# A change to a kernel

A Trainium2 kernel in Tile. Each change is traced through the code before it is run; then its result is given, and at the end why.

## The inputs

From the reference program:

~~~python
D_MODEL = 1024
BATCH = 1
SEQ = 1024
DEPTH = 1
MIX_WIDTH = D_MODEL
PLE_DIM = 256
DA_WIDTH = MIX_WIDTH // 2
DA_HEADS = 4
DA_V_DIM = DA_WIDTH // DA_HEADS
DA_HEAD_DIM = DA_V_DIM // 2
ROT_DIM = DA_HEAD_DIM // 4
ROPE_THETA = 500000.0
Q_BLOCK = 128
HG_WIDTH = MIX_WIDTH - DA_WIDTH
HG_HEADS = 4
HG_KEY_DIM = HG_WIDTH // HG_HEADS
HG_VAL_DIM = HG_WIDTH // HG_HEADS
CHUNK = 64
D_FF = 2816
CONV_WIDTH = 3
EPS = 1e-6
IN_SPLIT_SIZES = (
    DA_HEADS * 2 * DA_HEAD_DIM,
    DA_HEADS * 2 * DA_HEAD_DIM,
    DA_HEADS * DA_V_DIM,
    HG_HEADS * HG_KEY_DIM,
    HG_HEADS * HG_KEY_DIM,
    HG_HEADS * HG_KEY_DIM,
    HG_HEADS * HG_VAL_DIM,
    HG_HEADS * HG_VAL_DIM,
)
IN_COLS = sum(IN_SPLIT_SIZES)
IN_SPLIT_POINTS = tuple(int(c) for c in np.cumsum(IN_SPLIT_SIZES)[:-1])
kernel_name = "hybrid_diffattn_hgrn2_convglu_encoder"
_drawn_inputs = setup_inputs
def setup_inputs(seed: int = 0) -> dict:
    key = jax.random.key(seed)
    ks = jax.random.split(key, 24)
    f32 = jnp.float32
    def nrm(k, shape, scale):
        return jax.random.normal(k, shape, f32) * scale
    def gain(k, shape):
        return 1.0 + 0.05 * jax.random.normal(k, shape, f32)
    x = nrm(ks[0], (BATCH, SEQ, D_MODEL), 1.0)
    p = nrm(ks[1], (DEPTH, BATCH, SEQ, PLE_DIM), 1.0)
    offsets = jax.random.randint(ks[2], (BATCH, 1), 0, 1024, dtype=jnp.int32)
    positions = offsets + jnp.arange(SEQ, dtype=jnp.int32)[None, :]
    return {
        "x": x,
        "p": p,
        "positions": positions,
        "norm_mix_g": gain(ks[3], (DEPTH, D_MODEL)),
        "w_in": nrm(ks[4], (DEPTH, D_MODEL, IN_COLS), D_MODEL ** -0.5),
        "lam_q1": nrm(ks[5], (DEPTH, DA_HEAD_DIM), 0.1),
        "lam_k1": nrm(ks[6], (DEPTH, DA_HEAD_DIM), 0.1),
        "lam_q2": nrm(ks[7], (DEPTH, DA_HEAD_DIM), 0.1),
        "lam_k2": nrm(ks[8], (DEPTH, DA_HEAD_DIM), 0.1),
        "da_subln_g": gain(ks[9], (DEPTH, DA_V_DIM)),
        "hg_lb_gamma": gain(ks[10], (2, DEPTH + 1, HG_HEADS * HG_KEY_DIM)),
        "hg_norm_g": gain(ks[11], (DEPTH, HG_VAL_DIM)),
        "w_out": nrm(ks[12], (DEPTH, MIX_WIDTH, D_MODEL), MIX_WIDTH ** -0.5),
        "norm_ffn_g": gain(ks[13], (DEPTH, D_MODEL)),
        "w_ffn_gate": nrm(ks[14], (DEPTH, D_MODEL, D_FF), D_MODEL ** -0.5),
        "w_ffn_up": nrm(ks[15], (DEPTH, D_MODEL, D_FF), D_MODEL ** -0.5),
        "ffn_conv_w": nrm(ks[16], (DEPTH, CONV_WIDTH, D_FF), CONV_WIDTH ** -0.5),
        "ffn_conv_b": nrm(ks[17], (DEPTH, D_FF), 0.02),
        "w_ffn_down": nrm(ks[18], (DEPTH, D_FF, D_MODEL), D_FF ** -0.5),
        "norm_ple_g": gain(ks[19], (DEPTH, D_MODEL)),
        "w_ple": nrm(ks[20], (DEPTH, PLE_DIM, D_MODEL), PLE_DIM ** -0.5),
        "w_ple_gate": nrm(ks[21], (DEPTH, D_MODEL, D_MODEL), D_MODEL ** -0.5),
        "final_norm_g": gain(ks[22], (D_MODEL,)),
    }
def setup_inputs(seed=0):
    import zlib
    import numpy as np
    out = dict(_drawn_inputs(seed))
    spreads = {}
    factors = {'lam_q1': 64.0,
     'lam_k2': 3.056,
     'hg_lb_gamma': 3.796,
     'hg_norm_g': 2.912,
     'ffn_conv_b': 6.298,
     'norm_ple_g': 24.345,
     'da_subln_g': 2.764}
    for name, (base, spread) in spreads.items():
        noise = np.random.default_rng([zlib.crc32(name.encode()), seed]).standard_normal(out[name].shape)
        drawn = base * np.exp(spread * noise) if base else spread * noise
        out[name] = jnp.asarray(drawn.astype(out[name].dtype))
    for name, factor in factors.items():
        out[name] = (out[name] * factor).astype(out[name].dtype)
    return out
~~~

## The kernel

This version passes the check below. Parts that the changes do not touch are left out, as marked.

~~~python
from contextlib import ExitStack, nullcontext
import numpy as np
import concourse.bass as bass
from concourse import mybir
F32 = mybir.dt.float32
F32R = mybir.dt.float32r
I32 = mybir.dt.int32
U8 = mybir.dt.uint8
AF = mybir.ActivationFunctionType
ALU = mybir.AluOpType
AX = mybir.AxisListType
PSUM = bass.MemoryType.PSUM
P = 128
S = 1024
D = 1024
NS = S // P
EPS = 1e-6
LAMBDA_INIT = 0.2
TAIL = "tail"
BLOCKS = ("a11", "a12", "a22", "s3", "s1", "s4", "s2", "a21")
SYNC = mybir.DependencyInfo(mybir.DependencyClass.Sync, mybir.DependencyReason.DATA)
D_FF = 2816
NF = D_FF // P
MAGIC = 12582912.0
SPILLED = (0, 1, 2, 4, 5, 6)
_PI_DIGITS = "3.14159265358979323846264338327950288419716939937510582097494459230781640628620899"
def _turn_parts(scale):
    from decimal import Decimal, getcontext
    getcontext().prec = 70
    c = Decimal(scale) / (2 * Decimal(_PI_DIGITS))
    c -= int(c)
    c1 = round(c * 2**13)
    r = c - Decimal(c1) / 2**13
    c2 = round(r * 2**26)
    r -= Decimal(c2) / 2**26
    return c1 / 2.0**13, c2 / 2.0**26, float(np.float32(float(r)))
def _constants():
# ... lines 38 to 41 left out
    cst[:, 128:] = inv_freq[None, :]
    msk = np.zeros((P, 8, P), np.float32)
    i = np.arange(P)
    for l in range(7):
        b = i >> l
        msk[:, l, :] = ((b[:, None] >> 1) == (b[None, :] >> 1)) & (b[:, None] != b[None, :])
    msk[:, 7, :] = np.eye(P, dtype=np.float32)
    return cst, msk
def vw(ap, dims, off=0):
    return bass.AP(ap.tensor, ap.offset + off, [list(ap.ap[0])] + [list(d) for d in dims])
def f32(ap):
    return ap.bitcast(F32)
class Net:
    def __init__(self, ctx, tc, t):
# ... lines 56 to 59 left out
        g = self.g = ctx.enter_context(tc.tile_pool(name="g", bufs=1))
        self.psD = ctx.enter_context(tc.tile_pool(name="psD", bufs=2, space=PSUM))
        self.psB = ctx.enter_context(tc.tile_pool(name="psB", bufs=2, space=PSUM))
        self.psE = ctx.enter_context(tc.tile_pool(name="psE", bufs=4, space=PSUM))
        self.psS = ctx.enter_context(tc.tile_pool(name="psS", bufs=2, space=PSUM))
        self.pool_d = ctx.enter_context(tc.tile_pool(name="d", bufs=9))
        self.pool_w = ctx.enter_context(tc.tile_pool(name="w", bufs=6))
        self.pool_raw = ctx.enter_context(tc.tile_pool(name="raw", bufs=3))
        self.pool_c = ctx.enter_context(tc.tile_pool(name="c", bufs=15))
        self.pool_s = ctx.enter_context(tc.tile_pool(name="s", bufs=4))
        pool_dram = ctx.enter_context(tc.tile_pool(name="dram", bufs=1, space=bass.MemoryType.DRAM))
        self.xd = [pool_dram.tile([P, D], F32, name=f"xd{i}") for i in range(NS)]
        self.od = [pool_dram.tile([P, S], F32, name=f"od{i}") for i in range(8)]
        self.ed = [pool_dram.tile([P, D], F32, name=f"ed{i}") for i in range(NS)]
        self.md = [pool_dram.tile([P, 8, 512], F32, name=f"md{i}") for i in range(NF // 2)]
    def n(self, s):
        self.uid += 1
        return f"{s}{self.uid}"
    def d(self, shape, dt=F32, name="d"):
        return self.pool_d.tile([P] + shape, dt, tag="d", name=self.n(name))
    def w(self, shape, name="w"):
        return self.pool_w.tile([P] + shape, F32R, tag="w", name=self.n(name))
    def raw(self, shape):
        return self.pool_raw.tile([P] + shape, F32, tag="raw", name=self.n("raw"))
    def full(self, pool, tag, shape, dt, name, **kw):
        t = pool.tile([P, 1024], dt, tag=tag, name=self.n(name), **kw)
        n = int(np.prod(shape))
        if n < 1024:
            t = t[:, 0:n]
        if len(shape) == 1:
            return t
        d = "abcdef"[:len(shape)]
        return t.rearrange("p (%s) -> p %s" % (" ".join(d), " ".join(d)), **dict(zip(d, shape)))
    def c(self, shape, dt=F32, name="c"):
        return self.full(self.pool_c, "c", shape, dt, name)
    def c2(self, shape, dt=F32, name="e"):
        return self.full(self.pool_c2, "c2", shape, dt, name)
    def small(self, k, tag="sm", dt=F32, bufs=4):
        return self.pool_s.tile([P, k], dt, tag=f"{tag}{k}", name=self.n(tag), bufs=bufs)
    def D(self):
        return self.psD.tile([P, 512], F32, tag="D", name=self.n("D"))
    def B(self):
        return self.psB.tile([P, 1024], F32, tag="B", name=self.n("B"))
    def Sm(self):
        return self.psS.tile([P, 512], F32, tag="S", name=self.n("S"))
    def split(self, src, mk, lo_eng=None, hi_eng=None):
        nc = self.nc
        hi, lo = mk(), mk()
        self.split_into(hi, lo, src, lo_eng, hi_eng)
        return hi, lo
    def split_into(self, hi, lo, src, lo_eng=None, hi_eng=None):
        nc = self.nc
        if hi_eng is None:
            nc.scalar.activation(hi, src, AF.Copy)
        else:
            hi_eng.tensor_copy(hi, src)
        (lo_eng or nc.vector).tensor_tensor(out=lo, in0=src, in1=f32(hi), op=ALU.subtract)
    def mm3(self, out, terms, new=True):
        n = len(terms)
        for i, ((ah, al), (bh, bl)) in enumerate(terms):
            for j, (a, b) in enumerate(((ah, bh), (ah, bl), (al, bh))):
                m = self.nc.tensor.matmul(out, a, b, start=new and i == 0 and j == 0, stop=i == n - 1 and j == 2,
                                      skip_group_check=not new)
        return m.ins
    def store(self, out, in_):
        self.stores.append(self.nc.sync.dma_start(out=out, in_=in_).ins)
    def load(self, out, in_, free=False):
        n = self.lag
        with self.after(self.prev if self.prev is not None else self.stores[-n] if len(self.stores) >= n and not free else None):
            i = self.nc.sync.dma_start(out=out, in_=in_).ins
        self.loaded = i
        if self.serial:
            self.prev = i
    def after(self, i):
        return self.tc.issue_after(i) if i is not None else nullcontext()
# ... lines 135 to 148 left out
    def norm_tile(self, x, gb, tag, out=None, scratch=None):
        nc = self.nc
        xs = out if out is not None else self.c([1024])
        ssq = self.small(1, tag + "q")
        nc.scalar.activation(xs if scratch is None else scratch, x, AF.Square, accum_out=ssq)
        v = self.small(1, tag + "v")
        nc.vector.tensor_scalar(v, ssq, -0.5 / D, -0.5 * EPS, ALU.mult, ALU.add)
        r = self.rsq(v, 1, tag)
        nc.vector.scalar_tensor_tensor(xs, x, r, gb, ALU.mult, ALU.mult)
        return xs
    def new_hT(self):
        return [[[self.d([4, 512], F32R, "hT") for _ in range(2)] for _ in range(2)] for _ in range(2)]
    def put_hT(self, hT, xs, s):
        nc = self.nc
        half, o = s // 4, (s % 4) * 128
        for dg in range(2):
            ps = self.Sm()
            for j in range(4):
                k = dg * 4 + j
                nc.tensor.transpose(ps[:, j * 128:(j + 1) * 128], xs[:, k * 128:(k + 1) * 128], self.ident)
            hi, lo = hT[half][dg]
            pv = ps.rearrange("p (j s) -> p j s", j=4)
            self.split_into(hi[:, :, o:o + 128], lo[:, :, o:o + 128], pv)
    def hT_l(self, hT, k, s):
        hi, lo = hT[s // 4][k // 4]
        o = (s % 4) * 128
        return hi[:, k % 4, o:o + 128], lo[:, k % 4, o:o + 128]
    def hT_r(self, hT, k, half):
        hi, lo = hT[half][k // 4]
        return hi[:, k % 4, :], lo[:, k % 4, :]
    def setup(self):
        nc, t, g = self.nc, self.t, self.g
        cst = g.tile([P, 136], F32, name="cst")
        nc.scalar.dma_start(out=cst, in_=t["cst"])
        self.ident = cst[:, 0:128]
        self.invf = cst[:, 128:136]
        self.gb = self.gb_load("norm_mix_g")
        z = self.small(P, "warm", bufs=1)
        nc.gpsimd.memset(z, 0.0)
        ps = self.Sm()
        for _ in range(18):
            nc.tensor.matmul(ps[:, 0:128], z, z, start=True, stop=True)
    def setup2(self):
        nc, t, g = self.nc, self.t, self.g
        self.msk = g.tile([P, 8, P], U8, name="msk")
        mf = self.c([8, P])
        nc.sync.dma_start(out=mf, in_=t["msk"])
        nc.gpsimd.tensor_copy(self.msk, mf)
        st = self.c([P])
        nc.gpsimd.memset(st, 0.0)
        nc.sync.dma_start(out=st[0:66, :], in_=t["ffn_conv_w"].rearrange("o j (f p) -> (o j f) p", p=P))
        nc.sync.dma_start(out=st[66:88, :], in_=t["ffn_conv_b"].rearrange("o (f p) -> (o f) p", p=P))
# ... lines 201 to 204 left out
        ps = self.Sm()
        nc.tensor.transpose(ps[:, 0:128], st, self.ident)
        cols = self.cols = g.tile([P, P], F32, name="cols")
        nc.vector.tensor_copy(cols, ps[:, 0:128])
        self.cw = lambda j, f: cols[:, j * 22 + f: j * 22 + f + 1]
        self.cb = lambda f: cols[:, 66 + f: 67 + f]
        self.norm_g = cols[:, 105:106]
        self.ple_g = lambda k: cols[:, 106 + k:107 + k]
        self.subln = g.tile([P, 1], F32, name="subln")
        nc.vector.tensor_scalar(self.subln, cols[:, 104:105], 1.0 - LAMBDA_INIT, None, ALU.mult)
# ... lines 215 to 225 left out
        self.lb = g.tile([P, 2, 4], F32, name="lb")
        self.lb1 = g.tile([P, 2, 4], F32, name="lb1")
# ... lines 228 to 234 left out
        ls = self.small(2, "lam")
        nc.vector.tensor_reduce(ls, vw(lam, [[128, 2], [1, 64]]), AX.X, ALU.add)
        nc.scalar.activation(ls, ls, AF.Exp)
        self.nlam = g.tile([P, 1], F32, name="nlam")
        nc.vector.tensor_tensor(out=self.nlam, in0=ls[:, 1:2], in1=ls[:, 0:1], op=ALU.subtract)
        nc.vector.tensor_scalar(self.nlam, self.nlam, -LAMBDA_INIT, None, ALU.add)
    def setup_rotary(self):
# ... lines 242 to 245 left out
        pf = wk[:, 512:640]
        nc.gpsimd.memset(pf, 0.0)
        nc.sync.dma_start(out=pi[0:8, :], in_=t["positions"].rearrange("o (t p) -> (o t) p", p=P))
        v.tensor_copy(pf[0:8, :], pi[0:8, :])
        ps = self.Sm()
        nc.tensor.transpose(ps[:, 0:128], pf, self.ident)
        pos = wk[:, 640:648]
        v.tensor_copy(pos, ps[:, 0:8])
        cnt = [0]
        def T():
            cnt[0] += 64
            return wk[:, cnt[0] - 64:cnt[0]]
        def rnd(dst, src):
            v.tensor_scalar(dst, src, MAGIC, MAGIC, ALU.add, ALU.subtract)
        ang, a, r, acc, sml, q = T(), T(), T(), T(), T(), T()
        v.tensor_tensor(out=ang.rearrange("p (t f) -> p t f", t=8), in0=vw(pos, [[1, 8], [0, 8]]),
                        in1=vw(self.invf, [[0, 8], [1, 8]]), op=ALU.mult)
        inv2pi = float(np.float32(0.15915494309189535))
        first = True
# ... lines 265 to 285 left out
        for shift, nm in ((0.25, "cos16"), (0.0, "sin16")):
# ... lines 287 to 291 left out
            tab = g.tile([P, 8, 2, 8], F32, name=nm)
# ... lines 293 to 301 left out
        def load(n):
            for s in range(len(xts), min(n, NS)):
                xts.append(self.c2([1024], name="x"))
                self.load(out=xts[s], in_=x[0, s * P:(s + 1) * P, :])
# ... lines 306 to 315 left out
    def wcols(self, w, c0, n=128):
        hi, lo = self.w([8, n]), self.w([8, n])
        raw = self.raw([8, n])
        self.load(out=raw, in_=w[:, c0:c0 + n].rearrange("(k p) c -> p k c", p=P), free=True)
        self.split_into(hi, lo, raw, self.nc.gpsimd)
        return hi, lo
    def wpair(self, w, ca, cb, mk=None, first_eng=None):
        out = []
        for kg in range(2):
            mk = mk or (lambda: self.w([4, 256]))
            hi, lo = mk(), mk()
            raw = self.raw([4, 256])
            for j, c0 in enumerate((ca, cb)):
                self.load(out=raw[:, :, j * 128:(j + 1) * 128],
                                       in_=w[kg * 512:(kg + 1) * 512, c0:c0 + 128].rearrange("(k p) c -> p k c", p=P), free=True)
            self.split_into(hi, lo, raw, self.nc.gpsimd if kg or first_eng is None else first_eng)
            out += [(hi[:, k, :], lo[:, k, :]) for k in range(4)]
        return out
    def wrows(self, w, r0, c0, nk, mk=None, lo_eng=None):
        out = []
        for kp in range(0, nk, 2):
            mk = mk or (lambda: self.w([2, 512]))
            hi, lo = mk(), mk()
            raw = self.raw([2, 512])
            self.load(out=raw, in_=w[r0 + kp * P:r0 + (kp + 2) * P, c0:c0 + 512].rearrange("(k p) c -> p k c", p=P))
            self.split_into(hi, lo, raw, lo_eng or self.nc.gpsimd)
            out += [(hi[:, k, :], lo[:, k, :]) for k in range(2)]
        return out
    def hg_in(self, h, st):
        t = {}
        def cols(i, name):
            hi, lo = self.wcols(self.t["w_in"][0], 1536 + 512 * i + h * 128)
            yield
            dst = t[i] = self.c([1024], name=name)
            for half in range(2):
                ps = self.D()
                self.mm3(ps, [((hi[:, k, :], lo[:, k, :]), self.hT_r(self.hT, k, half)) for k in range(8)])
                self.nc.vector.tensor_copy(dst[:, half * 512:half * 512 + 512], ps)
                yield 5.2
            if i == 2:
                self.hg_gates(h, t, st)
        return [cols(0, "q"), cols(1, "F"), cols(2, "F")]
    def hg_gates(self, h, t, st):
        nc = self.nc
        q, F = t[0], [t[1], t[2]]
        K = [self.c([1024], name="K") for _ in range(2)]
        for z in range(2):
            nc.scalar.activation(K[z], F[z], AF.Sigmoid, scale=-1.0)
            nc.scalar.activation(F[z], F[z], AF.Sigmoid)
        for z in range(2):
            nc.vector.tensor_scalar(K[z], K[z], self.lb1[:, z, h:h + 1], None, ALU.mult)
            nc.vector.tensor_scalar(F[z], F[z], self.lb1[:, z, h:h + 1], self.lb[:, z, h:h + 1], ALU.mult, ALU.add)
        st.extend([K, F, q])
    def hg_in_v(self, h, st):
        nc, w, hT = self.nc, self.t["w_in"][0], self.hT
        wp = self.wpair(w, 3072 + h * 128, 3584 + h * 128)
        yield
        v, gs = self.c([8, 128], name="v"), self.c([8, 128], name="gs")
        for s2 in range(4):
            ps = self.D()
            for j in range(2):
                s = s2 * 2 + j
                self.mm3(ps[:, j * 256:(j + 1) * 256], [(self.hT_l(hT, k, s), wp[k]) for k in range(8)])
            pv = ps.rearrange("p (j z c) -> p j z c", j=2, z=2)
            o2 = slice(2 * s2, 2 * s2 + 2)
            nc.scalar.activation(v[:, o2, :], pv[:, :, 0, :], AF.Copy)
            nc.scalar.activation(gs[:, o2, :], pv[:, :, 1, :], AF.Copy)
            yield 5.2
        sg = self.c([8, 128], name="sg")
        nc.scalar.activation(sg, gs, AF.Sigmoid)
        nc.gpsimd.tensor_tensor(out=gs, in0=gs, in1=sg, op=ALU.mult)
        st.extend([v, gs])
    def squares(self, ps, x, y, n, off=False):
        for c in range(8):
            for b in range(128 // n):
                o = c * 128 + b * n
                t = o + (n if b == 0 else -n) if off else o
                self.nc.tensor.matmul(ps[b * n:(b + 1) * n, t:t + n], x[:, o:o + n], y(t, n), start=True, stop=True)
    def hgrn(self, h, st):
        nc = self.nc
        K, F, q = st[:3]
        kd = self.c2([1024], name="kd")
        nc.gpsimd.tensor_tensor(out=kd, in0=K[0], in1=K[1], op=ALU.add)
        Y = self.pool_d.tile([P, 2, 1024], F32, tag="Y", name=self.n("Y"), bufs=1)
        for z in range(2):
            nc.vector.tensor_tensor(out=Y[:, 1 - z, :], in0=F[z], in1=q, op=ALU.mult)
        A = self.c2([8, 128], name="A")
        ps = self.B()
        self.squares(ps, kd, lambda o, n: q[:, o:o + n], 64)
        pc = ps.rearrange("p (c t) -> p c t", c=8)
        for b in range(128 // 64):
            pb = slice(b * 64, b * 64 + 64)
            nc.vector.tensor_tensor(out=A[pb, :, pb], in0=pc[pb, :, pb],
                                    in1=vw(self.ident, [[0, 8], [1, 64]], b * 64)[pb], op=ALU.mult)
        yield 3.0
        for l in range(7):
            hh = 1 << l
            n = 1024 // hh
            nb = 512 // hh
            ps = self.B()
            X = self.c2([1024], name="X")
            for z in range(2):
                nc.scalar.activation(vw(X, [[2 * hh, nb], [1, hh]], z * hh), vw(K[z], [[2 * hh, nb], [1, hh]], z * hh),
                                     AF.Copy)
            if l < 6:
                self.squares(ps, X, lambda o, n: vw(Y, [[2 * hh, n // (2 * hh)], [1024 + hh, 2], [1, hh]], o), 64)
            else:
                self.squares(ps, X, lambda o, n: Y[:, o // 64 % 2, o:o + n], 64, True)
            kf = vw(K[0], [[2 * hh, nb], [1, hh]])
            nc.vector.tensor_tensor(out=kf, in0=kf, in1=vw(F[0], [[2, nb], [0, hh]], 1), op=ALU.mult)
            kb = vw(K[1], [[2 * hh, nb], [1, hh]], hh)
            nc.gpsimd.tensor_tensor(out=kb, in0=kb, in1=vw(F[1], [[2, nb], [0, hh]]), op=ALU.mult)
            yf = vw(Y, [[2 * hh, nb], [1, hh]], 1024 + hh)
            nc.vector.tensor_tensor(out=yf, in0=yf, in1=vw(F[0], [[2, nb], [0, hh]]), op=ALU.mult)
            yb = vw(Y, [[2 * hh, nb], [1, hh]])
            nc.vector.tensor_tensor(out=yb, in0=yb, in1=vw(F[1], [[2, nb], [0, hh]], 1), op=ALU.mult)
            for z in range(2):
                nc.gpsimd.tensor_tensor(out=F[z][:, 0:n // 2], in0=vw(F[z], [[2, n // 2]]),
                                        in1=vw(F[z], [[2, n // 2]], 1), op=ALU.mult)
            for b in range(2):
                pb, o = slice(b * 64, b * 64 + 64), (b if l < 6 else 1 - b) * 64
                to, frm = A[pb, :, o:o + 64], ps.rearrange("p (c t) -> p c t", c=8)[pb, :, o:o + 64]
                if l < 6:
                    nc.vector.copy_predicated(to, vw(self.msk, [[0, 8], [1, 64]], l * 128 + o)[pb], frm)
                else:
                    nc.vector.tensor_copy(to, frm)
            yield 4.0
        dec = self.small(16, "dec")
        for z in range(2):
            nc.vector.tensor_copy(dec[:, z * 8:z * 8 + 8], F[z][:, 0:8])
        yield "v"
        v, gs = st[3:]
        St, kvs = [self.c2([8, 128], name="St") for _ in range(2)], []
        for z in range(2):
            ps = self.B()
            KT = self.c2([8, 128], name="KT")
            for c in range(z, z + 7):
                nc.tensor.transpose(ps[:, c * 128:(c + 1) * 128], K[z][:, c * 128:(c + 1) * 128], self.ident)
            nc.scalar.activation(KT[:, z:z + 7, :],
                                 ps[:, z * 128:(z + 7) * 128].rearrange("p (c t) -> p c t", c=7), AF.Copy)
            kvs.append(self.B())
            for c in range(z, z + 7):
                nc.tensor.matmul(kvs[z][:, c * 128:(c + 1) * 128], KT[:, c, :], v[:, c, :], start=True, stop=True)
            yield 3.5
        for i in range(7):
            for z in range(2):
                c, to = (i, i + 1) if z == 0 else (7 - i, 6 - i)
                kvc = kvs[z][:, c * 128:(c + 1) * 128]
                if i == 0:
                    nc.vector.tensor_copy(St[z][:, to, :], kvc)
                else:
                    nc.vector.scalar_tensor_tensor(St[z][:, to, :], St[z][:, c, :], dec[:, z * 8 + c:z * 8 + c + 1],
                                                   kvc, ALU.mult, ALU.add)
        yield 4.0
        po = self.B()
        for c in range(8):
            sl = slice(c * 128, c * 128 + 128)
            nc.tensor.matmul(po[:, sl], A[:, c, :], v[:, c, :], start=True, stop=False)
            if c > 0:
                nc.tensor.matmul(po[:, sl], Y[:, 1, sl], St[0][:, c, :], start=False, stop=(c == 7))
            if c < 7:
                nc.tensor.matmul(po[:, sl], Y[:, 0, sl], St[1][:, c, :], start=False, stop=True)
        yield 5.0
        o = self.c2([8, 128], name="o")
        sq = self.c2([8, 128], name="sq")
        oT = self.oT[4 + h] = (self.c2 if 4 + h in SPILLED else self.c)([1024], name="oT")
        pov = po.rearrange("p (c t) -> p c t", c=8)
        halves = [slice(0, 4), slice(4, 8)]
        rs = []
        for hs in halves:
# ... lines 486 to 491 left out
        for i, hs in enumerate(halves):
            nc.vector.tensor_tensor(out=o[:, hs, :], in0=o[:, hs, :], in1=vw(rs[i], [[1, 4], [0, 128]]), op=ALU.mult)
        yield 8.0
        yield TAIL
        for half in range(2):
            ps = self.Sm()
            for j in range(4):
                nc.tensor.transpose(ps[:, j * 128:(j + 1) * 128], o[:, half * 4 + j, :], self.ident)
            nc.scalar.activation(oT[:, half * 512:half * 512 + 512], ps, AF.Copy, scale=self.norm_g)
        yield 0.9
# ... lines 502 to 517 left out
    def da_qk(self, h, out, mk=None):
        nc, w = self.nc, self.t["w_in"][0]
        wp = self.wpair(w, h * 128, 512 + h * 128, mk, self.nc.gpsimd if mk is None else self.nc.vector)
        yield
        qk = [self.c([4, 2, 128], name="qk") for _ in range(2)]
        for s2 in range(4):
# ... lines 524 to 527 left out
            pv = ps.rearrange("p (s z c) -> p s z c", s=2, z=2)
            o = slice(2 * (s2 % 2), 2 * (s2 % 2) + 2)
            nc.scalar.activation(qk[s2 // 2][:, o, 0, :], pv[:, :, 0, :], AF.Copy, scale=0.125)
            nc.scalar.activation(qk[s2 // 2][:, o, 1, :], pv[:, :, 1, :], AF.Copy)
            yield 5.2
        tmp = self.c([2, 2, 4, 4, 16])
        for half in range(2):
            t = qk[half]
            X = vw(t, [[256, 4], [64, 4], [1, 16]])
            tm = tmp[:, half]
            for i in range(2):
                nc.gpsimd.tensor_tensor(out=tm[:, i], in0=X, in1=vw(self.rot[i], [[16, 4], [0, 4], [1, 16]], half * 64),
                                        op=ALU.mult)
            nc.vector.tensor_tensor(out=vw(t, [[256, 4], [64, 4], [1, 8]]), in0=tm[:, 0, :, :, 0:8],
                                    in1=tm[:, 1, :, :, 8:16], op=ALU.subtract)
            nc.vector.tensor_tensor(out=vw(t, [[256, 4], [64, 4], [1, 8]], 8), in0=tm[:, 0, :, :, 8:16],
                                    in1=tm[:, 1, :, :, 0:8], op=ALU.add)
        yield "late"
        for z in range(2):
            hi, lo = self.c([1024], F32R, "qkT"), self.c([1024], F32R, "qkT")
            for half in range(2):
                ps = self.D() if mk is None else self.Sm()
                for j in range(4):
                    nc.tensor.transpose(ps[:, j * 128:(j + 1) * 128], qk[half][:, j, z, :], self.ident)
                sl = slice(half * 512, half * 512 + 512)
                self.split_into(hi[:, sl], lo[:, sl], ps)
            out.append((hi, lo))
        yield 1.8
    def attn(self, h, qkT, v):
# ... lines 557 to 560 left out
        def score(qt):
# ... lines 562 to 568 left out
            scs = [self.B() for _ in range(2)]
            qq = slice(qt * 128, qt * 128 + 128)
            mm = None
            for n in range(2):
                kk = slice(n * 512, n * 512 + 512)
                for j, (a, b) in enumerate(((0, 0), (0, 1), (1, 0))):
                    for m in (1, 0):
                        pr = slice(m * 64, m * 64 + 64)
                        with self.after(mm), self.tc.high_priority(offset=200):
                            first = mm is None
                            mm = nc.tensor.matmul(scs[m][:, kk], qs[a][pr, qq], ks[b][pr, kk], start=j == 0, stop=j == 2).ins
                        if first and self.last_exp is not None:
                            self.tc.add_manual_dep(mm, self.last_exp.name, SYNC, reason="both maps at once")
# ... lines 582 to 593 left out
        def av(qt):
# ... lines 595 to 598 left out
            for kk in range(2):
                ps = self.Sm()
                for i in range(4):
                    k = kk * 4 + i
                    nc.tensor.transpose(ps[:, i * 128:(i + 1) * 128], e[:, k * 128:(k + 1) * 128], self.ident)
                nc.scalar.activation(wT[:, kk * 4:kk * 4 + 4, :].rearrange("p k q -> p (k q)"), ps, AF.Copy)
            po = self.Sm()
# ... lines 606 to 609 left out
        def fin_norm(half):
            o, ssq, s0 = halves[half]
            v4 = self.small(4, "atv")
            nc.vector.scalar_tensor_tensor(v4, s0, -0.5 * EPS, s0, ALU.mult, ALU.mult)
            nc.vector.scalar_tensor_tensor(v4, ssq, -0.5 / 128, v4, ALU.mult, ALU.add)
            r = self.rsq(v4, 4, "at")
            nc.gpsimd.tensor_tensor(out=o, in0=o, in1=vw(r, [[1, 4], [0, 128]]), op=ALU.mult)
        def fin_tr(half):
            o = halves[half][0]
            ps = self.Sm()
            for j in range(4):
                nc.tensor.transpose(ps[:, j * 128:(j + 1) * 128], o[:, j, :], self.ident)
            nc.scalar.activation(oT[:, half * 512:half * 512 + 512], ps, AF.Copy, scale=self.subln)
        for i in range(8):
# ... lines 624 to 641 left out
    def wout(self, r0, n, mk=None, lo_eng=None):
        return self.wrows(self.t["w_out"][0], r0, n * 512, 4, mk, lo_eng)
    def spill(self, i):
        if i in SPILLED:
            self.store(out=self.od[i], in_=self.oT[i])
            self.oT[i] = None
    def head(self, t, i, sl):
        for o in range(0, sl.stop - sl.start, 512):
            hi, lo = t[:, 0, o:o + 512], t[:, 1, o:o + 512]
            if self.oT[i] is None:
                if o == 0:
                    raw = self.raw([sl.stop - sl.start])
                    self.load(out=raw, in_=self.od[i][:, sl])
                self.split_into(hi, lo, raw[:, o:o + 512])
            else:
                self.split_into(hi, lo, self.oT[i][:, sl.start + o:sl.start + o + 512])
    def out_piece(self, s, n, wp, sp):
        ps = self.D()
        sl = slice(s * 128, s * 128 + 128)
        self.mm3(ps, [((sp[k][0][:, sl], sp[k][1][:, sl]), wp[k]) for k in range(4)])
        xs = self.xr[s][:, n * 512:n * 512 + 512]
        self.nc.vector.tensor_tensor(out=xs, in0=ps, in1=xs, op=ALU.add)
    def out_a(self):
# ... lines 665 to 667 left out
        for k in range(4):
            if k == 3:
                yield "heads"
            t = self.d([2, 1024], F32R, name="osp")
            self.head(t, k, slice(0, 1024))
            sp.append((t[:, 0, :], t[:, 1, :]))
        self.load_x()
# ... lines 675 to 681 left out
    def w2(self, shape, dt=F32R):
        return self.pool_w2.tile([P] + shape, dt, tag="w2", name=self.n("w2"))
    def ct(self, shape, dt=F32, name="ct"):
        return self.pool_ct.tile([P] + shape, dt, tag="ct", name=self.n(name))
    def wf(self, shape):
        return self.pool_w.tile([P] + shape, F32, tag="w", name=self.n("wf"))
    def out_b(self):
        nc = self.nc
        gb = self.gb_load("norm_ffn_g", self.wf([1024]))
        wps = [self.wout(512, 0, lo_eng=nc.vector),
               self.wout(512, 1, lambda: self.w2([2, 512]))]
        sp = None
        self.T = {}
        wg, wu = self.t["w_ffn_gate"][0], self.t["w_ffn_up"][0]
        mkr = lambda: self.raw([4, 256])
        self.ahead = []
        self.pin = None
        for s in range(NS):
            if s % 4 == 0:
                sl = slice(s * 128, s * 128 + 512)
                sp = []
                for k in range(4):
# ... lines 704 to 706 left out
            for n in range(2):
                ps = self.D()
                cs = slice((s % 4) * 128, (s % 4) * 128 + 128)
                self.out_mm = self.mm3(ps, [((sp[k][:, 0, cs], sp[k][:, 1, cs]), wps[n][k]) for k in range(4)])
                xs = self.xr[s][:, n * 512:n * 512 + 512]
# ... lines 712 to 714 left out
            if s == 7:
                raws = self.s_raw(wu, 0, lambda: self.c([4, 256]))
            if s:
                self.put_T(self.xr[s - 1], s - 1)
# ... lines 719 to 727 left out
        u = self.unit(wg, 1, self.banks_ds, None, self.gate_done(1), True,
                      self.s_raw(wg, 256, lambda: self.w2([4, 256], F32)))
        next(u)
        next(u)
# ... lines 732 to 745 left out
    def t_put(self, name, src, o, lo_eng):
        for k0, nk, hi, lo in self.T[name]:
            self.split_into(hi[:, :, o:o + 128], lo[:, :, o:o + 128], src[:, k0:k0 + nk, :], lo_eng)
    def t_k(self, name, k):
        for k0, nk, hi, lo in self.T[name]:
            if k0 <= k < k0 + nk:
                return hi[:, k - k0, :], lo[:, k - k0, :]
    def put_T(self, y, s):
        nc, v, p = self.nc, self.nc.vector, self.nc.gpsimd
        o = (s % 4) * 128
        pv = []
        for dg in range(2):
            ps = self.Sm()
            for j in range(4):
                k = dg * 4 + j
                self.turned = nc.tensor.transpose(ps[:, j * 128:(j + 1) * 128], y[:, k * 128:(k + 1) * 128], self.ident).ins
            pv.append(ps.rearrange("p (j s) -> p j s", j=4))
        if s == 0:
            for nm in ("b11", "b21", "t3"):
                self.t_new(nm)
        if s == 4:
            for nm in ("b22", "t1", "t2", "t4"):
                self.t_new(nm)
        os = slice(o, o + 128)
        b11, b21 = [[f32(part[i][:, :, os]) for part in self.T["t3"]] for i in (2, 3)]
        if s < 4:
            raw = y.rearrange("p (i k s) -> p i k s", i=2, k=4)
            for j, to in ((0, b11), (1, b21)):
                nc.scalar.activation(raw[:, j], pv[j], AF.Copy)
                for i in range(2):
                    nc.sync.dma_start(out=to[i], in_=raw[:, j, 2 * i:2 * i + 2, :])
            self.t_put("b11", pv[0], o, None)
            self.t_put("b21", pv[1], o, None)
# ... lines 779 to 783 left out
        for i in range(2):
            k = slice(2 * i, 2 * i + 2)
            v.tensor_tensor(out=t1[:, k, :], in0=pv[0][:, k, :], in1=b11[i], op=ALU.subtract)
        nc.scalar.activation(t3, pv[0], AF.Copy)
# ... lines 788 to 792 left out
        for i in range(2):
            k = slice(2 * i, 2 * i + 2)
            p.tensor_tensor(out=t4[:, k, :], in0=b21[i], in1=t2[:, k, :], op=ALU.subtract)
        self.t_put("t2", t2, o, p)
# ... lines 797 to 799 left out
    def load_x(self):
        nc, t = self.nc, self.t
        self.xr = []
        for i in range(8):
            xt = self.c([1024], name="x")
            self.load(out=xt, in_=t["x"][0, i * 128:(i + 1) * 128, :])
            self.xr.append(xt)
    def gb_load(self, name, gb=None):
        if gb is None:
            gb = self.c([1024], name="gb")
        a = self.t[name]
        if len(a.shape) == 1:
            a = a.rearrange("(o d) -> o d", o=1)
        if self.stores:
            self.load(out=gb, in_=a.to_broadcast([P, D]))
        else:
            self.nc.scalar.dma_start(out=gb, in_=a.to_broadcast([P, D]))
        return gb
    def s_raw(self, w, c0, mk):
        raws = [mk(), mk()]
        for i in range(2):
            self.load(out=raws[i], in_=w[i * 512:(i + 1) * 512, c0:c0 + 256].rearrange("(k p) c -> p k c", p=P))
        return raws
    def s_ops(self, w, c0, mk, raws=None):
        nc, v, p = self.nc, self.nc.vector, self.nc.gpsimd
        raws = raws or self.s_raw(w, c0, mk)
        a11, a12, a21, a22 = [raws[i][:, :, j * 128:j * 128 + 128] for j in range(2) for i in range(2)]
# ... lines 827 to 848 left out
        def mult(bank, sn, tn, new):
            st = get(sn)
            self.mm3(bank, [((st[:, 0, k, :], st[:, 1, k, :]), self.t_k(tn, k)) for k in range(4)], new)
# ... lines 852 to 859 left out
        def m2():
            with self.after(self.out_mm if raws is None and early else None):
                mult(bk[0], "a12", "b21", False)
            done("c11", out, bk[0])
# ... lines 864 to 886 left out
    def banks_b(self):
        return [self.psE.tile([P, 512], F32, tag="E", name=self.n("E")) for _ in range(4)]
    def banks_ds(self):
        return [self.D(), self.D(), self.Sm(), self.Sm()]
    def conv(self, f, a):
        nc, v = self.nc, self.nc.vector
        c = self.c([1024], name="cv")
        nc.scalar.activation(c, a, AF.Identity, bias=self.cb(f), scale=self.cw(1, f))
        v.scalar_tensor_tensor(c[:, 1:1024], a[:, 0:1023], self.cw(0, f), c[:, 1:1024], ALU.mult, ALU.add)
        v.scalar_tensor_tensor(c[:, 0:1023], a[:, 1:1024], self.cw(2, f), c[:, 0:1023], ALU.mult, ALU.add)
        nc.scalar.activation(c, c, AF.Gelu)
        self.gates[f] = c
    def gate_done(self, j):
        def f(what, out, bank):
            if what == "c11":
                self.nc.scalar.activation(out[0][:, 0:512], bank, AF.Copy)
            else:
                self.conv(2 * j + int(what == "c2"), out[int(what == "c2")])
        return f
    def up_done(self, j, early=False):
        nc, v = self.nc, self.nc.vector
        def f(what, out, bank):
            k = int(what == "c2")
            if what == "c11":
# ... lines 911 to 914 left out
                return
            h = slice(0, 1024) if early or k else slice(512, 1024)
            g = self.gates[2 * j + k][:, h]
            nc.gpsimd.tensor_tensor(out=out[k][:, h], in0=out[k][:, h], in1=g, op=ALU.mult)
            a11, a21 = out[0][:, 0:512], out[0][:, 512:1024]
            md = lambda nm, n=1: self.md[j][:, BLOCKS.index(nm):BLOCKS.index(nm) + n, :]
            if not k:
                self.store(out=md("a11"), in_=a11)
# ... lines 923 to 935 left out
    def up(self):
        wg, wu = self.t["w_ffn_gate"][0], self.t["w_ffn_up"][0]
        mkr, mkw = lambda: self.raw([4, 256]), lambda: self.w2([4, 256], F32)
        for j in range(NF // 2):
            if j:
# ... lines 941 to 963 left out
    def op_of(self, src, lo_eng):
        t = self.d([2, 2, 512], F32R, "op")
        self.split_into(t[:, 0], t[:, 1], src, lo_eng)
        return t
    def down_w(self, u, i, j, r):
        w = self.t["w_ffn_down"][0]
        r0 = 2 * u * P
        self.load(out=r, in_=w[r0:r0 + 512, j * 512:j * 512 + 512].rearrange("(k i p) c -> i p k c", i=2, p=P)[i])
        return r
    def down_m(self, u, nm, r):
        for k in range(2):
            with self.after(self.prev):
                self.nc.sync.dma_start(out=r[:, k, :], in_=self.md[u + k][:, BLOCKS.index(nm), :])
        return r
    def down_blocks(self, u, first=False):
# ... lines 979 to 981 left out
        def room(nm):
            if nm[0] in "as":
                return self.c([2, 512], name="mb")
            if first and nm in ("b11", "b21"):
                return self.raw([2, 512])
            if nm in ("b11", "b22", "b12") and (first or nm != "b12"):
                return self.w2([2, 512], F32)
            return self.wf([2, 512])
        def get(nm):
            if nm not in have:
                if nm in sums:
                    x, y, to = sums[nm]
                    x, y = get(x), get(y)
                    t = room(nm) if to is None else have.pop(to)
                    v.tensor_tensor(out=t, in0=x, in1=y, op=ALU.subtract)
                    have[nm] = t
# ... lines 998 to 1002 left out
        def op(nm):
            return self.op_of(get(nm), v)
# ... lines 1005 to 1007 left out
        def get(nm):
            if nm not in raws:
                i = int(nm[1]) - 1
                if nm[0] == "a":
                    r = raws[nm] = self.c([2, 512], name="mb")
                    for k in range(2):
                        self.nc.sync.dma_start(out=r[:, k, :], in_=self.md[0][:, BLOCKS.index("a%d%d" % (i + 1, k + 1)), :])
                else:
                    r = raws[nm] = self.raw([2, 512])
                    self.load(out=r, in_=self.t["w_ffn_down"][0][0:256, i * 512:i * 512 + 512].rearrange("(k p) c -> p k c", p=P))
            return raws[nm]
        def op(nm):
            if nm not in have:
                have[nm] = self.op_of(get(nm), self.nc.vector)
            return have[nm]
        return get, op
    def down_mult(self, bank, parts, new):
        for q, (s, tt) in enumerate(parts):
            for i in range(4):
                sl = slice(i * 128, i * 128 + 128)
                self.mm3(bank[i], [((s[:, 0, k, sl], s[:, 1, k, sl]), (tt[:, 0, k, :], tt[:, 1, k, :]))
                                   for k in range(2)], new and q == 0)
                if q == len(parts) - 1:
                    yield i
    def down_chunk(self, blocks, kinds, acc, rest=None, last=None):
        v = self.nc.vector
        X, Y = kinds
        def add(to, bank):
            v.tensor_tensor(out=to, in0=bank, in1=to, op=ALU.add)
        def xq(i, r, c):
            return self.xr[4 * r + i][:, c * 512:c * 512 + 512]
        def mult(bank, sn, tn, new, extra=None):
            parts = [(rest(extra[0]), rest(extra[1]))] if rest and extra else []
            parts += [(op(sn), op(tn)) for _, op in blocks]
            return self.down_mult(bank, parts, new)
        def ask(*names):
            for nm in names:
                for get, _ in blocks:
                    get(nm)
# ... lines 1047 to 1064 left out
        if last:
            for i in (4, 5, 6, 7, 0, 1, 2, 3):
                for n in range(0 if i >= 4 else 1, 2):
                    xs = self.xr[i][:, n * 512:n * 512 + 512]
                    self.nc.gpsimd.tensor_tensor(out=xs, in0=xs, in1=acc(i % 4), op=ALU.add)
        bx = X()
        for i in mult(bx, "s1", "t1", True):
# ... lines 1072 to 1083 left out
    def down(self):
        nc = self.nc
        a = [self.ct([2, 512], name="acc") for _ in range(2)]
        acc = lambda i: a[i // 2][:, i % 2, :]
        self.xr = [None] * 8
        for n, i in enumerate((4, 5, 6, 7, 0, 1, 2, 3)):
# ... lines 1090 to 1098 left out
    def emb(self):
        nc, t = self.nc, self.t
        wp = []
        for n in range(2):
            hi, lo = self.w([2, 512]), self.w([2, 512])
            raw = self.raw([2, 512])
            self.load(out=raw, in_=t["w_ple"][0][:, n * 512:n * 512 + 512].rearrange("(k p) c -> p k c", p=P), free=True)
            self.split_into(hi, lo, raw, nc.gpsimd)
            wp.append((hi, lo))
        yield
# ... lines 1109 to 1143 left out
    def ple(self):
        nc, t, v = self.nc, self.t, self.nc.vector
        self.prev = self.loaded
        def gate(s, hl, r, mid=None):
# ... lines 1148 to 1166 left out
            for i, (c0, c1) in enumerate(((0, 512), (512, 768), (768, 1024))):
                ns, half, o = slice(c0, c1), c0 // 512, slice(c0 % 512, c0 % 512 + c1 - c0)
                ps = self.psE.tile([P, 512], F32, tag="E", name=self.n("E"))
# ... lines 1170 to 1185 left out
        def turned():
            return self.psE.tile([P, 512], F32, tag="E", name=self.n("E")) if early[0] else self.Sm()
        early = [True]
        def rms(s):
            ssq, vh = self.small(1, "plq"), self.small(1, "plv")
            nc.scalar.activation(self.c([1024], name="sq"), self.xr[s], AF.Square, accum_out=ssq)
            v.tensor_scalar(vh, ssq, -0.5 / D, -0.5 * EPS, ALU.mult, ALU.add)
            return self.rsq(vh, 1, "pl")
        def turn(s):
            x = self.xr[s]
            hl = hi, lo = self.c([8, 128], F32R, "h3"), self.c([8, 128], F32R, "h3")
            for dg in range(2):
                ps = turned()
                for j in range(4):
                    k = dg * 4 + j
                    nc.tensor.transpose(ps[:, j * 128:(j + 1) * 128], x[:, k * 128:(k + 1) * 128], self.ident)
                self.split_into(hi[:, dg * 4:dg * 4 + 4, :], lo[:, dg * 4:dg * 4 + 4, :],
                                ps.rearrange("p (j s) -> p j s", j=4))
            return hl
# ... lines 1205 to 1211 left out
    def run(self, g):
        for _ in g:
            pass
    def build(self):
# ... lines 1216 to 1219 left out
        with tc.tile_pool(name="xa", bufs=8) as px:
# ... lines 1221 to 1228 left out
                def load(i):
                    while i < len(items) and isinstance(items[i], str):
                        i += 1
                    if i < len(items) and i not in ready:
                        ready.add(i)
                        next(items[i])
# ... lines 1235 to 1255 left out
            def filler():
                items = []
                for h in range(4):
                    items += self.hg_in(h, st[h]) + ["hq%d" % h]
                    if h == 3:
                        items += [self.emb(), "emb"]
                    items += [self.hg_in_v(h, st[h]), "hv%d" % h]
                    if h == 1:
                        items.append(self.da_v(1, v))
                    if h < 3:
                        items += [self.da_qk(h + 1, qk[h + 1]), "da%d" % (h + 1)]
                return stream(items + [self.out_a()])
# ... lines 1268 to 1295 left out
            def fill(mark=None, t=1e9):
                while t > 0:
                    c = next(f, mark)
                    if c == mark:
                        return
                    if isinstance(c, float):
                        t -= c
# ... lines 1303 to 1322 left out
        with tc.tile_pool(name="xb", bufs=4) as pw2, tc.tile_pool(name="xt", bufs=4) as pct:
# ... lines 1324 to 1329 left out
def tile_net(ctx, tc, t):
    Net(ctx, tc, t).build()
_INS = ["x", "p", "positions", "norm_mix_g", "w_in", "lam_q1", "lam_k1", "lam_q2", "lam_k2", "da_subln_g",
        "hg_lb_gamma", "hg_norm_g", "w_out", "norm_ffn_g", "w_ffn_gate", "w_ffn_up", "ffn_conv_w", "ffn_conv_b",
        "w_ffn_down", "norm_ple_g", "w_ple", "w_ple_gate", "final_norm_g"]
def kernel(**inputs):
# ... lines 1336 to 1342 left out
    for name, a in feed.items():
        arrays[f"in_{name}"] = a
        t[name] = nc.dram_tensor(f"in_{name}", a.shape, mybir.dt.from_np(a.dtype), kind="ExternalInput").ap()
    t["out"] = nc.dram_tensor("out_0", (1, S, D), F32, kind="ExternalOutput").ap()
# ... lines 1347 to 1352 left out
~~~

## The check

Each version is built for the chip and then run in the instruction-level simulator with its race detector on. The run must end, and the outputs must be finite and agree with the reference within bounds. A version can fail by a data race, a semaphore race, a deadlock, NaN or inf, wrong values, a read of memory that it has not written, or a refusal by the build. The simulator fills memory that was never written with NaN and refuses most reads of bytes that still belong to an earlier tile. Tile gives a tile its slot at its first write; tiles of one tag take their slots in the order in which the code first writes them, while other ready work may be reordered; a deadlock over slots is found when the kernel is built. The race detector takes semaphore waits and drains, with what follows from them, as order. Queue order serves between TensorE's matmuls and transposes, except in the row-tile case below; on another engine it does not order a compute instruction's write after an earlier compute instruction's read, whatever the distance. It also counts as data races, when nothing orders them, two engines on one PSUM bank and 32-partition quadrant, reads included; two matmuls from different row tiles of one tiling mode into one bank and quadrant; and two Pool instructions in which different Q7 cores both read or both write the same 16 partitions, the cores being counted from each operand's start partition. A wait on an engine's compute instruction covers its earlier compute instructions. Most reads of SBUF or PSUM bytes last written under another tensor's name are refused, padding included.

## Change 1, to the kernel above

~~~diff
--- before.py
+++ after.py
@@ -401,16 +401,16 @@
             nc.vector.tensor_tensor(out=Y[:, 1 - z, :], in0=F[z], in1=q, op=ALU.mult)
         A = self.c2([8, 128], name="A")
         ps = self.B()
-        self.squares(ps, kd, lambda o, n: q[:, o:o + n], 64)
+        self.squares(ps, kd, lambda o, n: q[:, o:o + n], 32)
         pc = ps.rearrange("p (c t) -> p c t", c=8)
-        for b in range(128 // 64):
-            pb = slice(b * 64, b * 64 + 64)
+        for b in range(128 // 32):
+            pb = slice(b * 32, b * 32 + 32)
             nc.vector.tensor_tensor(out=A[pb, :, pb], in0=pc[pb, :, pb],
-                                    in1=vw(self.ident, [[0, 8], [1, 64]], b * 64)[pb], op=ALU.mult)
+                                    in1=vw(self.ident, [[0, 8], [1, 32]], b * 32)[pb], op=ALU.mult)
         yield 3.0
         for l in range(7):
             hh = 1 << l
-            n = 1024 // hh
+            nf = 1024 // hh
             nb = 512 // hh
             ps = self.B()
             X = self.c2([1024], name="X")
@@ -418,7 +418,8 @@
                 nc.scalar.activation(vw(X, [[2 * hh, nb], [1, hh]], z * hh), vw(K[z], [[2 * hh, nb], [1, hh]], z * hh),
                                      AF.Copy)
             if l < 6:
-                self.squares(ps, X, lambda o, n: vw(Y, [[2 * hh, n // (2 * hh)], [1024 + hh, 2], [1, hh]], o), 64)
+                self.squares(ps, X, lambda o, n: vw(Y, [[2 * hh, n // (2 * hh)], [1024 + hh, 2], [1, hh]], o),
+                             32 if l < 5 else 64)
             else:
                 self.squares(ps, X, lambda o, n: Y[:, o // 64 % 2, o:o + n], 64, True)
             kf = vw(K[0], [[2 * hh, nb], [1, hh]])
@@ -430,13 +431,14 @@
             yb = vw(Y, [[2 * hh, nb], [1, hh]])
             nc.vector.tensor_tensor(out=yb, in0=yb, in1=vw(F[1], [[2, nb], [0, hh]], 1), op=ALU.mult)
             for z in range(2):
-                nc.gpsimd.tensor_tensor(out=F[z][:, 0:n // 2], in0=vw(F[z], [[2, n // 2]]),
-                                        in1=vw(F[z], [[2, n // 2]], 1), op=ALU.mult)
-            for b in range(2):
-                pb, o = slice(b * 64, b * 64 + 64), (b if l < 6 else 1 - b) * 64
-                to, frm = A[pb, :, o:o + 64], ps.rearrange("p (c t) -> p c t", c=8)[pb, :, o:o + 64]
+                nc.gpsimd.tensor_tensor(out=F[z][:, 0:nf // 2], in0=vw(F[z], [[2, nf // 2]]),
+                                        in1=vw(F[z], [[2, nf // 2]], 1), op=ALU.mult)
+            n = 32 if l < 5 else 64
+            for b in range(128 // n):
+                pb, o = slice(b * n, b * n + n), (b if l < 6 else 1 - b) * n
+                to, frm = A[pb, :, o:o + n], ps.rearrange("p (c t) -> p c t", c=8)[pb, :, o:o + n]
                 if l < 6:
-                    nc.vector.copy_predicated(to, vw(self.msk, [[0, 8], [1, 64]], l * 128 + o)[pb], frm)
+                    nc.vector.copy_predicated(to, vw(self.msk, [[0, 8], [1, n]], l * 128 + o)[pb], frm)
                 else:
                     nc.vector.tensor_copy(to, frm)
             yield 4.0
~~~

### Trace

1. The diff, all inside `hgrn`:
- Hunk 1a: the first `squares` call takes width 32 instead of 64; PSUM tile `ps` (tag "B", two banks), operands `kd`, `q`.
- Hunk 1b: the loop that writes the diagonal blocks of `A` (tag "c2") runs four trips of 32×32 instead of two of 64×64; reads `pc`, `self.ident`.
- Hunk 1c: `n = 1024 // hh` is renamed `nf`.
- Hunk 2: `squares` at levels 0 to 4 takes width 32, level 5 keeps 64.
- Hunk 3a: the GpSimd halving of `F[z]` uses `nf`.
- Hunk 3b: the copy from `ps` to `A` runs `128 // n` trips with `n = 32 if l < 5 else 64`; reads `self.msk`.
No pool, tag or hand-written semaphore changes.

2. `squares` with n = 32. The line is `matmul(ps[b * n:(b + 1) * n, t:t + n], x[:, o:o + n], y(t, n), start=True, stop=True)`, with t = o when `off` is false.
- c=0: o = 0, 32, 64, 96; outputs at partitions 0-31, 32-63, 64-95, 96-127, columns o..o+31.
- c=4, b=0: o = 512, the first column of the second bank.
- c=7, b=3: o = 992, partitions 96-127, columns 992-1023, in bounds.
Is an output starting at partition 96 legal? The Trainium skill, page "TensorE: Matmul & The Clock Gate", allows column tile positions 0, 32, 64 and 96, taken from the output's start partition, and measures a 4×4 packing; it also carries a remark on a fault of quadrant 3 in the bus table, so a refusal here remains a small risk. The contraction spans all 128 partitions, so there is one row tile and no row-tile conflict. Each matmul has `start=True` and nothing accumulates, so clearing the written-bits of a bank quadrant harms no sum.

3. The moving operand at n = 32: `vw(Y, [[2 * hh, n // (2 * hh)], [1024 + hh, 2], [1, hh]], o)`. Count: l=0 gives 16·2·1 = 32; l=2 gives 4·2·4 = 32; l=4 gives 1·2·16 = 32. At l=5, n = 64 gives 1·2·32 = 64. Largest index at l=4, o=992: 992 + 1040 + 15 = 2047, the last element of the 2048 in `Y`. The shapes match the outputs.

4. The rename. Inside the lambdas `n` is a parameter, so the outer `n` is not captured. `nf // 2` is 512 at l=0 and 8 at l=6, the same as before; `dec` still reads `F[z][:, 0:8]`. The new `n` is set after the halving and before its only use. This hunk alters nothing.

5. PSUM reads. The diagonal loop reads `pc[pb, :, pb]` with pb = 0:32, 32:64, 64:96, 96:128: exactly the blocks step 2 writes. The `ident` view has offset b·32 and the same partitions, so it picks the diagonal part of the identity. One PSUM input per VectorE instruction, all operands starting in the same quadrant. In hunk 3b at l<5, `frm` is `[pb, :, b*32:b*32+32]`, again the written blocks; the mask offset is `l * 128 + o`, at most 4·128 + 96 + 31 = 639 of 1024. At l=5 the blocks are 64×64 and `squares` wrote 64×64; l=6 is as before. Tile orders TensorE writes against these VectorE reads from the access history of `ps`. No PSUM read falls on unwritten bytes.

6. Who writes each element of `A` before `matmul(po[:, sl], A[:, c, :], v[:, c, :], ...)` reads the whole 128×128 block? Before the change, the first loop wrote both 64×64 diagonal blocks in full, zeros included, and l=6 wrote the two off-diagonal 64×64 blocks by `tensor_copy`. After the change the first loop writes only four 32×32 diagonal blocks. Unwritten at that point inside the two 64×64 diagonal blocks: partitions 0-31 × columns 32-63, partitions 32-63 × columns 0-31, partitions 64-95 × columns 96-127, partitions 96-127 × columns 64-95, for every c.

7. Do the masks fill them? `b = i >> l` and the mask is `(b[:, None] >> 1) == (b[None, :] >> 1)` with `b[:, None] != b[None, :]`. At l<5 a pair lies in one aligned block of 2^(l+1) ≤ 32, so narrowing to 32×32 drops no masked element: at l=4, row 3 pairs with columns 16-31, row 112 with columns 96-111. At l=5, b = i >> 5: row 0 has b=0 and pairs with columns 32-63; row 40 has b=1 and pairs with columns 0-31; row 70 has b=2, columns 96-127; row 127 has b=3, columns 64-95. These are exactly the four gaps of step 6. `copy_predicated(to, mask, frm)` at l=5 covers `A[0:64, :, 0:64]` and `A[64:128, :, 64:128]` and writes where the mask is set. With l=6 the union is all of `A`, so the final matmul sees the same values as before.

8. Is the predicated copy at l=5 itself a read of unwritten bytes? Its destination now spans bytes that no instruction has written under the name of this `A` tile. `A` comes from `self.c2`, a rotating tag also used by `x`, `kd`, `X`, `St`, `KT`, `o`, `sq`, so the slot plausibly holds an earlier tile's bytes. The operands read are the mask and `frm`. Elements with a clear mask are the 32×32 diagonal blocks, written in hunk 1b under the right name; elements with a set mask are overwritten, so no old value is needed and none survives. Whether the simulator treats `to` as read over its full extent, the Trainium skill does not say. On the printed lines alone the instruction needs none of the stale bytes, and the slot is handed to `A` at the first write in hunk 1b, after the release of its earlier owner.

9. Neighbours on VectorE. The four diagonal writes and the predicated copies of each level (four at levels 0 to 4, two at level 5) touch disjoint partitions of `A` among themselves; a level's predicated copy overlaps the previous level's copy on the same block, a dependency on tile `A` that Tile tracks. No instruction has two SBUF inputs starting in different quadrants: mask and destination both start at b·n. No wait is removed. The order of first writes in tags "c2" and "B" is the same, so slot allocation gains no cycle; the `yield` costs are untouched, and the driver in `build` and `stream` is left out.

10. Weighing. Values are unchanged, every PSUM read is covered, and `A` is complete before the matmul that reads it, with the l=5 mask closing the gaps left by the narrower first loop. The riskiest new access is the l=5 `copy_predicated` into `A[pb, :, o:o + n]`, whose destination includes bytes not yet written; the mask line in `_constants` closes it, since it selects precisely those bytes for overwrite. If the destination counted as a read, the failure would be a stale read at head 0, level 5. A refusal of the output at partition 96 would come earlier but is less likely. The forecast is a pass, with a stale read as the main alternative.

Verdict before the run: it passes the check (chance of passing: 62 in 100).

### Result

The version passed the check. It also gave the right result on a Trainium2 chip.

## Why change 1 passed

A near version read memory that it had not written, or went out of bounds:

~~~text
RuntimeError: Attempt to read data for psum tensor B240_1589 (id: 81) accessed memory that's potentially conflicting with
  - B235_1565 (line 102, 
~~~

From that version to this one:

~~~diff
--- before.py
+++ after.py
@@ -402,14 +402,14 @@
         A = self.c2([8, 128], name="A")
         ps = self.B()
-        self.squares(ps, kd, lambda o, n: q[:, o:o + n], 64)
+        self.squares(ps, kd, lambda o, n: q[:, o:o + n], 32)
         pc = ps.rearrange("p (c t) -> p c t", c=8)
-        for b in range(128 // 64):
-            pb = slice(b * 64, b * 64 + 64)
+        for b in range(128 // 32):
+            pb = slice(b * 32, b * 32 + 32)
             nc.vector.tensor_tensor(out=A[pb, :, pb], in0=pc[pb, :, pb],
-                                    in1=vw(self.ident, [[0, 8], [1, 64]], b * 64)[pb], op=ALU.mult)
+                                    in1=vw(self.ident, [[0, 8], [1, 32]], b * 32)[pb], op=ALU.mult)
         yield 3.0
         for l in range(7):
             hh = 1 << l
-            n = 1024 // hh
+            nf = 1024 // hh
             nb = 512 // hh
             ps = self.B()
@@ -432,11 +432,12 @@
             nc.vector.tensor_tensor(out=yb, in0=yb, in1=vw(F[1], [[2, nb], [0, hh]], 1), op=ALU.mult)
             for z in range(2):
-                nc.gpsimd.tensor_tensor(out=F[z][:, 0:n // 2], in0=vw(F[z], [[2, n // 2]]),
-                                        in1=vw(F[z], [[2, n // 2]], 1), op=ALU.mult)
-            for b in range(2):
-                pb, o = slice(b * 64, b * 64 + 64), (b if l < 6 else 1 - b) * 64
-                to, frm = A[pb, :, o:o + 64], ps.rearrange("p (c t) -> p c t", c=8)[pb, :, o:o + 64]
+                nc.gpsimd.tensor_tensor(out=F[z][:, 0:nf // 2], in0=vw(F[z], [[2, nf // 2]]),
+                                        in1=vw(F[z], [[2, nf // 2]], 1), op=ALU.mult)
+            n = 32 if l < 5 else 64
+            for b in range(128 // n):
+                pb, o = slice(b * n, b * n + n), (b if l < 6 else 1 - b) * n
+                to, frm = A[pb, :, o:o + n], ps.rearrange("p (c t) -> p c t", c=8)[pb, :, o:o + n]
                 if l < 6:
-                    nc.vector.copy_predicated(to, vw(self.msk, [[0, 8], [1, 64]], l * 128 + o)[pb], frm)
+                    nc.vector.copy_predicated(to, vw(self.msk, [[0, 8], [1, n]], l * 128 + o)[pb], frm)
                 else:
                     nc.vector.tensor_copy(to, frm)
~~~

The change shrinks what TensorE writes into `ps`. At levels 0 to 4, `squares` with `32 if l < 5 else 64` fills only four 32×32 diagonal blocks per 128-column chunk. The read that follows has to shrink with it, and `n = 32 if l < 5 else 64` with `[pb, :, o:o + n]` makes `frm` exactly those blocks.

The near version already had the narrow `squares` at these levels, since the diff between the two leaves that call alone. It kept `for b in range(2)` and `[pb, :, o:o + 64]`. Its `copy_predicated` therefore read, among others, partitions 0-31 × columns 32-63, which no matmul had written under the new tile's name. The message fits: a read of B240_1589 met bytes of B235_1565. It names no level; level 0 is likely.

The rule comes from the check and the message: most reads of bytes last written under another tensor's name are refused. Here it covered source elements whose mask is clear. The original kernel made the same 64-wide read safely because `squares` wrote 64×64. The near version on a chip: not run.

`A` stays complete because the level 5 mask selects the four 32×32 gaps, and level 6 writes the off-diagonal 64×64 blocks.

The trace in hindsight. Step 5 decided it by matching `frm` to the blocks that step 2 counted; steps 6 and 7 closed the gaps in `A`. Step 8 rested on a guess, "The operands read are the mask and `frm`". The pass settles that the simulator accepts the level 5 destination with its unwritten bytes. The build accepted the output at partition 96, and the chip run gave the right result, which settles the doubt of step 2. Step 9 leaned on the left-out `build` and `stream` for slot order. Step 10 ranked the destination as the riskiest access, while the near version failed at the PSUM source that step 5 had closed.

To carry over. When a change narrows the blocks that matmuls write into a rotating PSUM tile, compare every reader's partition and column range with the written blocks, level by level, including the source of a `copy_predicated` where the mask is clear. Then check that the narrower copies still cover every element of the destination before it is read whole.
